# A change to a kernel

A Trainium2 kernel in raw Bass. Each change is traced through the code before it is run; then its result is given, and at the end why.

## The inputs

From the reference program:

~~~python
D_MODEL = 1024
BATCH = 1
SEQ = 256
DEPTH = 2
HEAD_DIM = 64
RET_HEADS = 4
FOX_HEADS = 4
RWKV_HEADS = 4
RET_W = RET_HEADS * HEAD_DIM
FOX_W = FOX_HEADS * HEAD_DIM
RWKV_W = RWKV_HEADS * HEAD_DIM
RET_CHUNK = 128
FOX_BLOCK = 128
ROPE_BASE = 10000.0
DECAY_LORA = 64
AAA_LORA = 64
GATE_LORA = 128
N_BRANCH = 3
D_FF = -(-(8 * D_MODEL) // (3 * 256)) * 256
NORM_EPS = 1e-6
RET_GN_EPS = 1e-5
RWKV_GN_EPS = 64e-5
RET_COLS = 4 * RET_W
FOX_COLS = 3 * FOX_W + FOX_HEADS
RWKV_COLS = 3 * RWKV_W + DECAY_LORA + AAA_LORA + GATE_LORA
GATE_COLS = N_BRANCH * D_MODEL
IN_COLS = RET_COLS + FOX_COLS + RWKV_COLS + GATE_COLS
GRID_W = 64
NQ_A = 4
NKV_A = 2
NQ_B = 4
NKV_B = 2
NH_C = 4
NQ_D = 4
NKV_D = 2
DIFF_DIM = HEAD_DIM // 2
BRANCH_W = 4 * HEAD_DIM
D_MIX = 4 * BRANCH_W
D_IN = (2 * NQ_A + 2 * NKV_A) * HEAD_DIM + (2 * NQ_B + 2 * NKV_B) * HEAD_DIM + 4 * NH_C * HEAD_DIM + (2 * NQ_D + 2 * NKV_D) * 2 * DIFF_DIM
Q_BLOCK = 128
WINDOW = 128
NA_KH = 8
NA_KW = 16
EPS = 1e-6
def setup_inputs(seed=0):
    out = dict(first_inputs(seed))
    for name, value in second_inputs(seed + 1).items():
        if name != "x":
            out[name + "_2"] = value
    return out
def setup_inputs(seed=0):
    import zlib
    import numpy as np
    out = dict(_drawn_inputs(seed))
    spreads = {}
    factors = {'ret_gn': 5.982,
     'fox_q_norm': 8.0,
     'fox_k_norm': 8.0,
     'rwkv_k_k': 8.0,
     'rwkv_k_a': 5.208,
     'rwkv_gn': 5.814,
     'norm_g_2': 6.055,
     'qn_a_2': 8.0,
     'kn_a_2': 8.0,
     'sink_b_2': 8.0,
     'rpb_c_2': 8.0,
     'lam_k1_2': 2.983,
     'lam_q2_2': 6.989,
     'lam_k2_2': 8.0,
     'subln_d_2': 8.0,
     'final_g_2': 2.783}
    for name, (base, spread) in spreads.items():
        noise = np.random.default_rng([zlib.crc32(name.encode()), seed]).standard_normal(out[name].shape)
        drawn = base * np.exp(spread * noise) if base else spread * noise
        out[name] = __import__('jax').numpy.asarray(drawn.astype(out[name].dtype))
    for name, factor in factors.items():
        out[name] = (out[name] * factor).astype(out[name].dtype)
    return out
~~~

## The kernel

This version passes the check below. Parts that the changes do not touch are left out, as marked.

~~~python
from contextlib import ExitStack
import numpy as np
import concourse.bass as bass
from concourse import mybir
F32 = mybir.dt.float32
F32R = mybir.dt.float32r
ALU = mybir.AluOpType
ACT = mybir.ActivationFunctionType
AX = mybir.AxisListType
P = 128
D = 1024
KT = D // P
S = 256
NT = S // P
DEPTH = 2
HD = 64
# ... lines 17 to 20 left out
FINAL = 3 * DEPTH
# ... lines 22 to 24 left out
RING = 6
# ... lines 26 to 49 left out
def constant_tables():
    i = np.arange(P)
# ... lines 52 to 58 stand in the diff
    t["tri"] = (j <= i[None]) * 1.0
    same = (j // CHUNK == i[None] // CHUNK)
# ... lines 61 to 103 left out
FFN_BASE = [SLOT1.count(s) for s in range(RING)]
GATE_ORDER = [8, 9, 10, 11, 4, 5, 6, 7, 0, 1, 2, 3]
# ... lines 106 to 113 stand in the diff
def put(ap, at, n):
    dims = [list(d) for d in ap.ap]
    dims.insert(at, [0, n])
    return bass.AP(tensor=ap.tensor, offset=ap.offset, ap=dims)
class Signal:
    def __init__(self, ctx, nc, name, per, step=1, credit=0):
        self.sem = ctx.enter_context(nc.semaphore(name)) if isinstance(name, str) else name
        self.per, self.step, self.credit = per, step, credit
    def after(self, layer, k):
        return self.sem, layer * (self.per * self.step) + (k + self.credit) * self.step
# ... lines 124 to 126 left out
def build(nc, x_in, w_in, w_fox, lora_w, p_all, w_out, w_gate_up, w_down, cols, vec1, mu, w_in2, w_out2,
          vec2, rpb, tables, out):
    with ExitStack() as ctx:
        def sb(name, shape):
            return ctx.enter_context(nc.sbuf_tensor(name, shape, F32))
        def sig(name, per, step=1, credit=0):
            return Signal(ctx, nc, name, per, step, credit)
        bank = [ctx.enter_context(nc.psum_tensor(f"bank{b}", [P, 512], F32)) for b in range(8)]
        x_at = -(-nc.sbuf_base // 32) * 32
        x = sb("x", [P, KT, S])
        h_high = ctx.enter_context(nc.sbuf_tensor("h_high", [P, KT, S], F32R))
# ... lines 138 to 140 left out
        ring = sb("ring", [P, RING, 2048])
        vec = sb("vec", [P, N_VEC1])
        yT = sb("yT", [P, 3, 2, S])
        lora = sb("lora", [P, 3, W4])
        w_f = sb("w_f", [P, KT, NH])
        gain = sb("gain", [P, FINAL + 1, KT])
# ... lines 147 to 149 left out
        small = sb("small", [P, 512])
        tab, at = {}, 0
        for n, w in TABLES.items():
# ... lines 153 to 159 stand in the diff
            return vec[:, VEC2[n][0]:VEC2[n][0] + VEC2[n][1]]
        rf = arena[:, 0:3584].rearrange("p (t c) -> p t c", t=NT)
# ... lines 162 to 170 left out
        fresh = scratch[:, 0:2048].rearrange("p (k s) -> p k s", k=KT)
        x_gained = scratch[:, 2048:4096].rearrange("p (k s) -> p k s", k=KT)
        squares = scratch[:, 10752:12800].rearrange("p (k s) -> p k s", k=KT)
        root = sb("root", [P, S])
# ... lines 175 to 183 left out
        high2 = [(*in_high, in_third), (in_high[0], in_third, in_high[1])]
        in_low = [nc.alloc_sbuf_tensor_at(f"in_low{i}", [P, KT, 256], F32R, offset=ring_at + 8192 * i) for i in range(4)]
        x_low = nc.alloc_sbuf_tensor_at("x_low", [P, KT, S], F32R, offset=x_at)
# ... lines 187 to 195 left out
        st = small[:, 16:512]
# ... lines 197 to 215 left out
        norms = Norm()
        in_hi = sig("in_high_done", 23)
        in_hi2 = goes_on(in_hi, G2)
        in_lo = sig("in_low_done", 23)
        in_lo2 = goes_on(in_lo, G2)
# ... lines 221 to 240 left out
        y_ready = sig("y_ready", 3)
        y_tp = sig("y_tp", 3)
        y_T = sig("y_T", 3)
# ... lines 244 to 260 left out
        fox = Att("fox", 4, 1)
        att = Att("att", 20, 4, fox)
# ... lines 263 to 326 left out
        x_ready = sig("x_ready", 4)
        b_full = goes_on(g_full, G2)
        b_out = goes_on(g_out, G2)
# ... lines 330 to 336 stand in the diff
        b_sink = sig("b_sink", 1)
        b_sinke = sig("b_sinke", 1)
        b_dss = sig("b_dss", 1)
# ... lines 340 to 344 left out
        rpb_in = sig("rpb_in", 1, 16)
# ... lines 346 to 352 stand in the diff
        r_qk = carve(5120, 2048)[0]
# ... lines 354 to 356 left out
        fx, f_sp, f_c = (st[:, 400 + 8 * i:408 + 8 * i].rearrange("p (t h) -> p t h", t=NT) for i in range(3))
        f_n = carve(10752, 1024)[0]
        f_qa, f_ka = (a.rearrange("p (t h c) -> p t h c", t=NT, h=NH) for a in carve(2048, 528, 528))
        r_eg, r_y = carve(3104, 512, 512)
# ... lines 361 to 364 left out
        a_y = carve(13824, 512)[0]
# ... lines 366 to 397 left out
        bias = carve(6656, 2048)[0].rearrange("p (t h s) -> p t h s", t=NT, h=NH)
        b_w = carve(8704, 1024)[0].rearrange("p (b c) -> p b c", b=2)
        b_eg_t = carve(9728, 512)[0]
        b_t2 = carve(10240, 512)[0]
# ... lines 402 to 411 left out
        def tile(ap):
            return ap.rearrange("o p n -> (o p) n")
        block = ctx.enter_context(nc.Block())
        @block.sync
        def _(sp):
            sp.dma_start(fresh[:, 0:4], x_in[:, 0:4]).then_inc(x_in_s.sem, 16)
            sp.dma_start(fresh[:, 4:8], x_in[:, 4:8]).then_inc(x_in_b.sem, 16)
            def load(signals, free, s, view, source):
                for f in free:
                    sp.wait_ge(*f)
                sp.dma_start(view, source).then_inc(signals[s].sem, 16)
# ... lines 423 to 426 left out
            for l in range(DEPTH):
                ll = slice(l, l + 1)
                for n in range(len(IN_STARTS)):
                    free = [g_full.after(l, n - 3)] if n >= 4 else [ffn_before(l, n)] if l else []
                    load(ring_in, free, SLOT1[n], ring[:, SLOT1[n], :], tile(w_in[ll, n]))
                    if n == 0:
                        sp.dma_start(w_f[:].rearrange("p k n -> p (k n)"), tile(w_fox[ll])).then_inc(wf_in.sem, 16)
                    if n == 3:
                        sp.dma_start(vec[:, 0:N_VEC1], vec1[ll].broadcast_to([P, N_VEC1])).then_inc(vec_in.sem, 16)
# ... lines 436 to 438 left out
                        sp.dma_start(w_mu, mu[ll].broadcast_to([P, 1024])).then_inc(mu_in.sem, 16)
# ... lines 440 to 458 left out
            for l in range(DEPTH):
                ll = slice(l, l + 1)
                for n in range(G2):
# ... lines 462 to 465 left out
                    load(ring_in2, free, SLOT2[n], ring[:, SLOT2[n], :], tile(w_in2[ll, n]))
                    if n == 4:
                        sp.wait_ge(*norms.summed.after(2 * DEPTH + l, 1))
                        sp.dma_start(vec[:, 0:N_VEC2], vec2[ll].broadcast_to([P, N_VEC2])).then_inc(vec2_in.sem, 16)
                    if n == 7:
                        sp.dma_start(bias_raw.rearrange("p t h r c -> p (t h r c)"), tile(rpb[ll])).then_inc(rpb_in.sem, 16)
# ... lines 472 to 481 stand in the diff
            def sum_squares(e):
                pe.wait_ge(*norms.folded.after(e, 1))
                for t in range(NT):
                    for c in range(2):
                        last = mm(bank[4][:, t * 4:t * 4 + 4], squares[:, c, t * P:(t + 1) * P], tab["ones"][:, 0:4],
                                  start=c == 0, stop=c == 1)
                last.then_inc(norms.summed.sem, 1)
            def spread_roots(e):
                pe.wait_ge(*norms.diag.after(SPREADS.index(e), 1))
                for t in range(NT):
                    last = mm(bank[5][:, t * P:(t + 1) * P], tab["ones"], diag[:, t, :], start=True, stop=True)
                last.then_inc(norms.spread.sem, 1)
# ... lines 494 to 501 left out
            def half_pair(n, t, e, l=None):
                w = [v[:].rearrange("p k n -> p (k n)").rearrange("p (k n) -> p k n", k=4) for v in split_operands(n, l)]
                for k in range(4):
                    c = n % 2 * 4 + k
                    if e is not None and n < 2 and t == 0 and k % 2 == 0:
                        pe.wait_ge(*norms.low.after(e, c // 2 + 1))
# ... lines 508 to 511 left out
            def group(l, g):
                pe.wait_ge(*in_lo.after(l, g + 1))
                if g >= 4 and g % 2 == 0:
                    pe.wait_ge(*g_out.after(l, g - 2))
                for t in range(NT):
                    if g < PAIRED1:
                        last = half_pair(g, t, 2 * l)
                    else:
                        last = token_major(split_operands(g), bank[g % 4][:, t * 256:(t + 1) * 256], t)
                last.then_inc(g_full.sem, 1)
            def fill(l, first, end):
                for n in range(first, end):
                    g, half, k2 = 11 + n // 4, n // 2 % 2, n % 2
                    if n % 4 == 0:
                        pe.wait_ge(*in_lo.after(l, g + 1))
# ... lines 527 to 570 left out
            def y_transposes(l, b, src, ready, k, done, to):
                pe.wait_ge(*ready.after(l, k))
                for c in range(2):
                    for t in range(NT):
                        last = tp(to[:, c * S + t * P:c * S + (t + 1) * P], src[:, t * W4 + c * P:t * W4 + (c + 1) * P], ident)
                last.then_inc(done.sem, 1)
# ... lines 577 to 591 left out
            def attention(l, a, i0, b0, items, comps, v, outputs_free=None, causal=False):
# ... lines 593 to 603 left out
                def weigh(h):
                    if comps == 1:
                        pe.wait_ge(*a.ex.after(l, i0 + h + 1))
# ... lines 607 to 630 left out
            def rw_difference(l):
                pe.wait_ge(*g_out.after(l, 4))
                pe.wait_ge(consts_in.sem, 16)
                pe.wait_ge(*norms.spread_out.after(2 * l, 1))
# ... lines 635 to 659 left out
            def rw_decay_sums(l):
# ... lines 661 to 664 left out
                for t in range(NT):
                    for h in range(NH):
                        c = (t * NH + h) * 4
                        last = mm(bank[6][0:HD, c:c + 4], w_lw[:, t * W4 + h * HD:t * W4 + (h + 1) * HD], tab["sel"],
                                  start=True, stop=True)
                last.then_inc(rw_fs.sem, 1)
# ... lines 671 to 677 stand in the diff
                    pe.wait_ge(*rt_hc.after(l, t))
                pe.sem_inc(passed.sem, 1)
                for h in range(NH):
                    b = bank[4 + h // 2]
                    c = (h % 2) * S
                    tp(b[0:HD, c:c + P], w_x[:, t, h, 0:HD], ident)
                    last = tp(b[0:HD, c + P:c + 2 * P], w_rt[:, t * W4 + h * HD:t * W4 + (h + 1) * HD], ident)
# ... lines 685 to 690 stand in the diff
            def rt_matrices(l, t):
                pe.wait_ge(*rt_T.after(l, 4 * t + 4))
# ... lines 693 to 798 left out
            def ffn(l):
# ... lines 800 to 832 left out
                pe.wait_ge(*norms.spread_out.after(e, 1))
# ... lines 834 to 843 left out
            for l in range(DEPTH):
# ... lines 845 to 885 left out
                values(2)
# ... lines 887 to 896 stand in the diff
                    fill(l, n, n + 1)
# ... lines 898 to 934 left out
            def piece(l, n, blocks=range(KT)):
# ... lines 936 to 963 left out
                if t == 0:
                    pe.wait_ge(*in_lo2.after(l, g + 1))
# ... lines 966 to 979 left out
            def rows(n, w=HD):
                return slice(n % (P // w) * w, n % (P // w) * w + w)
# ... lines 982 to 984 left out
            qk_c = z2[:, :, 1536:2048].rearrange("p t (h c) -> p t h c", c=HD)
# ... lines 986 to 992 stand in the diff
                piece(l, 10)
                scores, weigh, values = attention(l, att, 0, 0, shared, 1, lambda kt, h: z2[:, kt, 384 + h % 2 * HD:448 + h % 2 * HD])
# ... lines 995 to 1073 left out
                piece(l, 31)
                y_transposes(l, 3, a_y, b_mix, 4, b_mtp, bank[7])
# ... lines 1076 to 1083 stand in the diff
            def norm(e, source, save=None):
                for j in range(4):
                    act.wait_ge(*x_ready.after(e, j + 1))
# ... lines 1087 to 1094 stand in the diff
                    act.dma_start(x_kept, source).then_inc(save.sem, 16)
            def sums(e):
                act.wait_ge(*norms.summed.after(e, 1))
                f(sumsq, bank[4][:, 0:8].rearrange("p (t c) -> p t c", t=NT)[:, :, 0], ACT.Copy).then_inc(norms.sums.sem, 1)
            def scaled(to, source, scale):
# ... lines 1100 to 1102 left out
            def in_split2(l, n):
                act.wait_ge(*ring_in2[n % 4].after(l, n // 4 + 1))
                f(high2[l][n % 3][:], ring[:, n % 4, :].rearrange("p (k n) -> p k n", k=KT), ACT.Copy).then_inc(in_hi2.sem, 1)
            def in_split(l, n, slots, done):
                act.wait_ge(*slots[n % 4].after(l, n // 4 + 1))
                f(in_high[n % 2][:], ring[:, n % 4, :].rearrange("p (k n) -> p k n", k=KT), ACT.Copy).then_inc(done.sem, 1)
# ... lines 1109 to 1111 left out
            def group(l, g):
                act.wait_ge(*g_full.after(l, g + 1))
                if g < 11:
                    in_split(l, g + 2, ring_in, in_hi)
                if g == 0:
                    sums(2 * l)
                if g == 1:
                    act.wait_ge(*norms.root.after(2 * l, 1))
                b = bank[g % 4][:].rearrange("p (t c) -> p t c", t=2)
                if g < PAIRED1:
                    if g % 2:
                        to = rw[:, :, (g - 1) * 256:(g + 1) * 256] if g < 4 else rf[:, :, (g - 5) * 256:(g - 3) * 256]
                        for t in range(NT):
                            last = f(to[:, t], bank[(g - 1 + t) % 4][:], ACT.Copy, scale=rstd_x[:, t:t + 1])
                        last.then_inc(g_out.sem, 2)
                elif g < 11:
                    scaled(rf[:, :, (g - 4) * 256:(g - 3) * 256], b, rstd_x).then_inc(g_out.sem, 1)
                else:
                    m = 2 * GATE_ORDER[g - 11]
                    f(gate[:, m:m + 2, :], b, ACT.Copy).then_inc(g_out.sem, 1)
                if 11 <= g < 21:
                    in_split(l, g + 2, ring_in, in_hi)
                if g == 22:
                    fetch_x(l, x_saved, x_back)
            def gate_tanh(l, i):
                act.wait_ge(*gt_n.after(l, i + 1))
                g_ = gate[:, 16 - 8 * i:24 - 8 * i, :]
                f(g_, g_, ACT.Tanh, scale=0.5).then_inc(gt.sem, 1)
            def y_copy(l, b, tp_s, to, from_bank, done, scale=1.0):
                act.wait_ge(*tp_s.after(l, b + 1))
                f(to, from_bank[:].rearrange("p (c s) -> p c s", c=2), ACT.Copy, scale=scale).then_inc(done.sem, 1)
            def attention(l, a, i0, b0, comps, source, causal=False):
                def exps(n):
                    act.wait_ge(*a.mx.after(l, i0 + n + 1))
                    if n >= 2:
                        if comps == 1:
                            act.wait_ge(*a.tp.after(l, b0 + n - 1))
                        else:
                            act.wait_ge(*mixd.after(l, n // 2))
                    for t in range(NT):
                        i = (i0 + n) * 2 + t
                        c = seen(t, causal)
                        last = f(a_p[:, n % 2, c], source(n)[:, c], ACT.Exp,
                                 bias=nmax[:, i:i + 1], accum_out=psum_[:, i:i + 1])
                    last.then_inc(a.ex.sem, 1)
                def copy(h):
                    act.wait_ge(*a.tp.after(l, b0 + h + 1))
                    w = seen(1, causal).stop
                    f(a_pt[:, h % 2, 0:w], bank[6][:, 0:w], ACT.Copy).then_inc(a.pt.sem, 1)
                return exps, copy
            act.dma_start(table[:, 0:N_FIRST], tables[:, 0:N_FIRST]).then_inc(first_in.sem, 16)
            act.dma_start(gain[:], cols).then_inc(gains_in.sem, 16)
# ... lines 1164 to 1166 left out
            for l in range(DEPTH):
# ... lines 1168 to 1176 left out
                f(rows4(lo)[:, :, 2 * HD:W4], rw[:, :, 3 * W4 + 2 * HD:4 * W4], ACT.Tanh, scale=0.5).then_inc(rl_e.sem, 1)
# ... lines 1178 to 1181 left out
                f(w_lT[:, 2, :], bank[5][:, 0:S], ACT.Copy).then_inc(rl_T.sem, 1)
                group(l, 7)
                act.wait_ge(*rl_z.after(l, 2))
                f(w_lw_a, w_lw_a, ACT.Tanh, scale=0.5).then_inc(rl_ez.sem, 1)
                act.wait_ge(*rl_mm.after(l, 3))
                f(w_g, bank[4][:], ACT.Copy).then_inc(rl_g.sem, 1)
# ... lines 1188 to 1194 left out
                f(w_f3[0:HD, 0:32], bank[6][0:HD, 0:32], ACT.Copy).then_inc(rw_fc.sem, 1)
# ... lines 1196 to 1198 left out
                for a in range(2):
                    for t in range(NT):
                        act.wait_ge(*ret_tp.after(l, 2 * a + t + 1))
                        f(r_qkT[0:HD, a, :, t * P:(t + 1) * P], bank[4 + 2 * a + t][0:HD, :].rearrange("p (h s) -> p h s", h=NH),
                          ACT.Copy, scale=0.125 if a else 1.0).then_inc(ret_qk.sem, 1)
# ... lines 1204 to 1206 left out
                f(r_eg.rearrange("p (t c) -> p t c", t=NT), rf[:, :, 3 * W4:4 * W4], ACT.Tanh, scale=0.5).then_inc(ret_eg.sem, 1)
                act.drain()
                f(f_sp, f_sp, ACT.Ln, bias=one_col).then_inc(fox_sp.sem, 1)
# ... lines 1210 to 1221 left out
                group(l, 12)
                exps(2)
                copy(1)
                exps(3)
# ... lines 1226 to 1234 stand in the diff
                        f(m_art[0:HD, 2 * h2:2 * h2 + 2, :], bank[4 + h2][0:HD, :].rearrange("p (h c) -> p h c", h=2), ACT.Copy)\
                            .then_inc(rt_T.sem, 1)
                    for i, m in enumerate((m_bT, m_kT)):
# ... lines 1238 to 1243 stand in the diff
                        group(l, 17)
                    else:
                        group(l, 19)
                        group(l, 20)
# ... lines 1248 to 1255 left out
                    f(m_tz, bank[5][:].rearrange("p (h c) -> p h c", h=NH), ACT.Copy).then_inc(rt_txc.sem, 1)
# ... lines 1257 to 1260 left out
                def high(part, it, half, use, used=None, pair=None):
# ... lines 1262 to 1264 left out
                    f(w_split[part if pair is None else pair][:, 0, :], ring[:, 3 * half + part, :], ACT.Copy).then_inc(w_hi[part].sem, 1)
# ... lines 1266 to 1299 left out
            def next_high(l, g):
                act.wait_ge(*b_full.after(l, g + 1))
                in_split2(l, g + 3)
# ... lines 1303 to 1307 left out
            def gate_sigmoid(l, c0):
                e = b_eg_t.rearrange("p (t c) -> p t c", t=NT)
                f(e, z2[:, :, c0:c0 + W4], ACT.Tanh, scale=0.5).then_inc(b_eg.sem, 1)
            qs = HD ** -0.5
            for l in range(DEPTH):
# ... lines 1313 to 1316 left out
                act.wait_ge(*norms.root.after(2 * DEPTH + l, 1))
# ... lines 1318 to 1320 left out
                f(st[:, 200:202], st[:, 200:202], ACT.Exp).then_inc(b_lame.sem, 1)
# ... lines 1322 to 1332 left out
                gate_sigmoid(l, 512)
# ... lines 1334 to 1342 stand in the diff
                exps(1)
                y_copy(l, 0, b_mtp, mixT[0], bank[7], b_mT, 0.5)
                copy(0)
                next_high(l, 7)
# ... lines 1347 to 1353 left out
                f(st[:, 204:212], st[:, 204:212], ACT.Exp).then_inc(b_sinke.sem, 1)
# ... lines 1355 to 1375 left out
                exps, copy = attention(l, att, 12, 12, 2, lambda n: bank[4 + n % 2])
                exps(0)
                exps(1)
                y_copy(l, 2, b_mtp, mixT[2], bank[7], b_mT, 0.5)
# ... lines 1380 to 1403 stand in the diff
            stt, rec = nc.vector.scalar_tensor_tensor, nc.vector.reciprocal
            fence = dve.drain
            def norm(e, add, source, low):
                def low_part(j):
                    dve.wait_ge(*norms.high.after(e, j + 1))
                    for k in (2 * j, 2 * j + 1):
                        last = stt(low[:, k, :], source[:, k, :], gain[:, e, k:k + 1], h_high[:, k, :].bitcast(F32),
                                   ALU.mult, ALU.subtract)
                    last.then_inc(norms.low.sem, 1)
                for j in range(4):
                    add(j)
                    if j and low is not None:
                        low_part(j - 1)
                if low is not None:
                    low_part(3)
            def fold(e):
                dve.wait_ge(*norms.sq.after(e, 2))
                tt(squares[:, 0:2, :], squares[:, 0:2, :], squares[:, 2:4, :], ALU.add)
                dve.wait_ge(*norms.sq.after(e, 4))
                tt(squares[:, 4:6, :], squares[:, 4:6, :], squares[:, 6:8, :], ALU.add)
                fence()
                tt(squares[:, 0:2, :], squares[:, 0:2, :], squares[:, 4:6, :], ALU.add).then_inc(norms.folded.sem, 1)
            def diagonal(e):
                dve.wait_ge(*norms.root.after(e, 1))
                for t in range(NT):
                    last = ts(diag[:, t, :], ident, rstd_x[:, t:t + 1], None, ALU.mult)
                last.then_inc(norms.diag.sem, 1)
            def spread(e):
                dve.wait_ge(*norms.spread.after(SPREADS.index(e), 1))
                cp(root[:], bank[5][:, 0:S]).then_inc(norms.spread_out.sem, 1)
                fence()
            def in_split2(l, n):
# ... lines 1436 to 1441 stand in the diff
                   ALU.subtract).then_inc(low.sem, 1)
            def rope(dst, t1, t2, src, heads, name, half):
                c, s = (tab[f"rope_{name}_{k}"].rearrange("p (t c) -> p t c", t=NT) for k in "cs")
                tt(t1, src, put(c, 2, heads), ALU.mult)
# ... lines 1446 to 1455 left out
            def head_sums(sq, src, out_):
                tt(sq, src, src, ALU.mult)
                fence()
                return red(out_, sq, AX.X, ALU.add)
            def centre(dst, src, n, mean):
                red(mean, src, AX.X, ALU.add)
                fence()
                ts(mean, mean, 1.0 / HD, None, ALU.mult)
# ... lines 1464 to 1470 stand in the diff
                    src = bank[4 + n % 2][:]
                    w = seen(1, causal).stop
                    if mask is not None:
                        if n >= 2:
                            dve.wait_ge(*a.ex.after(l, i - 1))
                        shaped = [v if causal else v.rearrange("p (t s) -> p t s", t=NT) for v in (a_s[:, n % 2, 0:w], src[:, 0:w])]
                        tt(*shaped, mask(n), ALU.add)
                        fence()
                        src = a_s[:, n % 2, :]
                    m = nmax[:, 2 * i:2 * i + 2]
                    if causal:
                        for t in range(NT):
                            last = red(m[:, t:t + 1], src[:, seen(t, causal)], AX.X, ALU.max, negate=True)
                        last.then_inc(a.mx.sem, 1)
                    src = src.rearrange("p (t s) -> p t s", t=NT)
                    if not sink and not causal:
                        red(m, src, AX.X, ALU.max, negate=True).then_inc(a.mx.sem, 1)
                    elif sink:
                        red(m, src, AX.X, ALU.max)
# ... lines 1490 to 1495 stand in the diff
                    if n in between:
                        between[n]()
# ... lines 1498 to 1522 left out
            def arrived(j):
                dve.wait_ge(*(x_in_s, x_in_b)[j // 2].after(0, 1))
                nc.vector.memset(stats[:, 100 + j:101 + j], 0.0).then_inc(x_ready.sem, 1)
# ... lines 1526 to 1529 left out
            for l in range(DEPTH):
                fold(2 * l)
                dve.wait_ge(*wf_in.after(l, 1))
                tt(w_f[:], w_f[:], put(gain[:, 2 * l, :], 2, NH), ALU.mult).then_inc(f_gain.sem, 1)
# ... lines 1534 to 1585 left out
                ts(w_lw, w_lw, -0.5 * LOG_DECAY, -0.5 * LOG_DECAY, ALU.mult, ALU.add).then_inc(rw_lw.sem, 1)
# ... lines 1587 to 1602 left out
                tt(w_t1, bank[5][:], w_lw, ALU.subtract).then_inc(rw_cx.sem, 1)
# ... lines 1604 to 1619 left out
                head_sums(heads(rows4(f_n)), heads(fq), st[:, 0:16].rearrange("p (t h) -> p t h", t=NT)).then_inc(fox_ss.sem, 1)
# ... lines 1621 to 1625 left out
                stt(f_sp, fx, 0.0, f_sp, ALU.min, ALU.subtract).then_inc(fox_lf.sem, 1)
# ... lines 1627 to 1634 left out
                y8, c8 = bank[4][:].rearrange("p (g c) -> p g c", c=HD), r_c.rearrange("p (g c) -> p g c", c=HD)
# ... lines 1636 to 1639 left out
                ts(f_ka[:, :, :, HD:HD + 1], c_sum, -1.0, None, ALU.mult).then_inc(fox_aug.sem, 1)
                head_sums(r_y.rearrange("p (g c) -> p g c", c=HD), c8, st[:, 32:40]).then_inc(ret_var.sem, 1)
                in_split(l, 12, in_hi, in_lo)
                in_split(l, 13, in_hi, in_lo)
                def ret_end():
# ... lines 1645 to 1647 left out
                    tt(rows4(r_eg), rows4(r_eg), put(v1("ret_gn"), 1, NT), ALU.mult)
                    dve.wait_ge(*ret_rstd.after(l, 1))
# ... lines 1650 to 1657 stand in the diff
                def four(ap):
                    return ap.rearrange("p (h c) -> p h c", h=NH)
                def gate_scale(l, i):
                    dve.wait_ge(*g_out.after(l, 15 + 4 * i))
                    g_ = gate[:, 16 - 8 * i:24 - 8 * i, :]
                    tt(g_, g_, put(root[:], 1, 8), ALU.mult).then_inc(gt_n.sem, 1)
# ... lines 1664 to 1677 left out
                    fence()
                    tt(acc if i == 1 else mT[:, 2 * f2:2 * f2 + 2, :], acc, m, ALU.add).then_inc(mg_out.sem, 1)
# ... lines 1680 to 1686 stand in the diff
                    dve.wait_ge(*rt_a.after(l, t + 1))
                    tt(m_t, four(bank[4][:]), put(lev[0], 1, NH), ALU.mult)
                    fence()
                    tt(m_tt, mats[:, :, S:S + P], put(tab["lev0t"], 1, NH), ALU.mult)
# ... lines 1691 to 1696 stand in the diff
                        if v in slots[t]:
                            slots[t][v]()
# ... lines 1699 to 1715 left out
                    tt(m_g[0:HD].rearrange("p h (c v) -> p (h c) v", c=2), bank[4][0:HD, :].rearrange("p (g v) -> p g v", v=HD),
                       put(ident[0:HD, 0:HD], 1, 8), ALU.add).then_inc(rt_gc.sem, 1)
                    dve.wait_ge(*rt_h.after(l, t + 1))
                    cp(m_h[0:HD], bank[5][0:HD, :].rearrange("p (h c v) -> p h c v", h=NH, c=2)).then_inc(rt_hc.sem, 1)
                    fence()
                    def state(n, source):
                        tt(m_s[0:HD, n], source, put(w_fe[0:HD, n], 2, HD), ALU.mult).then_inc(rt_s.sem, 1)
# ... lines 1723 to 1746 left out
                    head_sums(c4, y4, r4).then_inc(rt_ysq.sem, 1)
# ... lines 1748 to 1758 left out
                    if t == 1:
                        last.then_inc(y_ready.sem, 1)
# ... lines 1761 to 1773 left out
                def ff_silu(it, half):
# ... lines 1775 to 1784 left out
                    tt(a_split[half][:, 1, :], t_, a_split[half][:, 0, :].bitcast(F32), ALU.subtract).then_inc(ff_act.sem, 1)
# ... lines 1786 to 1788 left out
                def mixed(j):
# ... lines 1790 to 1792 left out
                    last.then_inc(x_ready.sem, 1)
# ... lines 1794 to 1817 left out
                for n in range(2):
                    if l + 1 < DEPTH:
                        in_split(l + 1, n, in_hi, in_lo)
                    else:
                        in_split(0, n, in_hi2, in_lo2)
                def fed(j):
                    dve.wait_ge(*ff_end.after(l, j + 1))
                    k = slice(2 * j, 2 * j + 2)
                    tt(fresh[:, k, :], x[:, k, :], bank[4 + j][:].rearrange("p (f s) -> p f s", f=2), ALU.add)\
# ... lines 1827 to 1834 stand in the diff
                def silu_gate(l, n, c0):
                    dve.wait_ge(*b_eg.after(l, n))
                    stt(rows4(b_eg_t), rows4(b_eg_t), 1.0, z2[:, :, c0:c0 + W4], ALU.add, ALU.mult)
                def gated():
                    fence()
                    tt(a_y, a_y, b_eg_t, ALU.mult).then_inc(b_mix.sem, 1)
# ... lines 1841 to 1843 left out
                head_sums(q_t1, qk6(0), a12).then_inc(b_ss.sem, 1)
                dve.wait_ge(*vec2_in.after(l, 1))
                q0, k0 = VEC2["lam_q1"][0], VEC2["lam_k1"][0]
                tt(st[:, 260:324], vec[:, q0:q0 + 64], vec[:, k0:k0 + 64], ALU.mult)
                fence()
                red(st[:, 200:202], st[:, 260:324].rearrange("p (a c) -> p a c", a=2), AX.X, ALU.add).then_inc(b_lam.sem, 1)
# ... lines 1850 to 1862 left out
                in_split2(l, 8)
                silu_gate(l, 1, 512)
                dve.wait_ge(*b_lame.after(l, 1))
# ... lines 1866 to 1877 stand in the diff
                   put(v2("sink"), 2, NT), ALU.add).then_inc(b_sink.sem, 1)
                in_split2(l, 11)
                silu_gate(l, 2, 1280)
                dve.wait_ge(*b_sinke.after(l, 1))
                dve.wait_ge(*att.y.after(l, 2))
# ... lines 1883 to 1887 left out
                attention(l, att, 8, 4, 1, lambda n: bias[:, :, n, :], splits={1: lambda l: in_split2(l, 12)})
                dve.wait_ge(*b_out.after(l, 12))
                rope(q_rot, q_t1, q_t2, qk6(2560), 6, "half", 16).then_inc(b_rot.sem, 1)
                silu_gate(l, 3, 2304)
# ... lines 1892 to 1911 stand in the diff
                    dve.wait_ge(*wo2_end.after(l, j + 1))
# ... lines 1913 to 1928 stand in the diff
                n = sums.shape[1]
                pool.sem_inc(passed.sem, 1)
                if scale is not None:
                    nc.gpsimd.tensor_scalar(sums, sums, scale, bias, ALU.mult, ALU.add)
                    pool.drain()
                nc.gpsimd.tensor_tensor(out_, sums, minus_half.broadcast_to([P, n]), ALU.pow).then_inc(done.sem, 1)
            def norm(e):
                pool.wait_ge(*norms.sums.after(e, 1))
                inverse_root(rstd_x, sumsq, 1.0 / D, 1e-6, norms.root)
# ... lines 1938 to 1967 left out
            for l in range(DEPTH):
                pool.wait_ge(consts_in.sem, 16)
                pool.wait_ge(*b_ss.after(l, 1))
                inverse_root(st[:, 112:124], st[:, 100:112], 1.0 / HD, 1e-6, b_rs)
                pool.wait_ge(*rpb_in.after(l, 1))
                for t in range(NT):
                    nc.gpsimd.tensor_tensor(bias[:, t].rearrange("p h (r c) -> p h r c", r=4), bias_raw[:, t],
# ... lines 1975 to 1981 stand in the diff
    a = {n: np.asarray(v) for n, v in inputs.items()}
    def flat(names, widths):
        return np.concatenate([a[n].reshape(DEPTH, w) for n, w in zip(names, widths)], axis=1)
    lora_w = np.zeros((DEPTH, 3, P, W4), np.float32)
    for i, n in enumerate(("rwkv_w2", "rwkv_a2", "rwkv_g2")):
# ... lines 1987 to 1993 left out
        return np.concatenate([np.stack(halves, axis=1), by_columns(w, starts[paired:])], axis=1)
# ... lines 1995 to 1997 left out
    for first, step, n in ((0, 2, "mix_norm"), (1, 2, "ffn_norm"), (2 * DEPTH, 1, "norm_g_2")):
# ... lines 1999 to 2040 left out
~~~

## The check

Each version is built for the chip and then run in the instruction-level simulator with its race detector on. The run must end, and the outputs must be finite and agree with the reference within bounds. A version can fail by a data race, a semaphore race, a deadlock, NaN or inf, wrong values, a read of memory that it has not written, or a refusal by the build. The simulator fills memory that was never written with NaN and refuses most reads of bytes that still belong to an earlier tile. The race detector takes semaphore waits and drains, with what follows from them, as order. Queue order serves between TensorE's matmuls and transposes, except in the row-tile case below; on another engine it does not order a compute instruction's write after an earlier compute instruction's read, whatever the distance. It also counts as data races, when nothing orders them, two engines on one PSUM bank and 32-partition quadrant, reads included; two matmuls from different row tiles of one tiling mode into one bank and quadrant; and two Pool instructions in which different Q7 cores both read or both write the same 16 partitions, the cores being counted from each operand's start partition. A wait on an engine's compute instruction covers its earlier compute instructions. Most reads of SBUF or PSUM bytes last written under another tensor's name are refused, padding included.

## Change 1, to the kernel above

~~~diff
--- before.py
+++ after.py
@@ -52,7 +52,7 @@
     j = i[:, None]
     t = {}
     t["ident"] = np.eye(P)
-    t["eps"] = np.tile(np.array([1.0, -0.5]), (P, 1))
+    t["eps"] = np.tile(np.array([1.0, -0.5, 1e-6]), (P, 1))
     t["ones"] = np.ones((P, P))
     t["dshift"] = (j == i[None] - 1) * 1.0 - (j == i[None])
     t["carry"] = (j == P - 1) * (i[None] == 0) * 1.0
@@ -106,8 +106,9 @@
 IN_STARTS = [RWKV0 + 256 * g for g in range(4)] + [256 * g for g in range(7)] + [GATE0 + 256 * m for m in GATE_ORDER]
 TABLES = {n: v.shape[1] for n, v in constant_tables().items()}
 N_TABLES = sum(TABLES.values())
-SPREADS = [*range(2 * DEPTH), FINAL]
+SPREADS = [*range(2 * DEPTH)]
 PAIRED1, PAIRED2 = 10, 12
+OUT_PIECES = ((0, 3), (3, 6), (6, 8))
 N_FIRST = TABLES["ident"] + TABLES["eps"] + TABLES["ones"]
 def seen(t, causal):
     return (slice(0, P), slice(P, P + S))[t] if causal else slice(t * S, t * S + S)
@@ -153,7 +154,7 @@
             tab[n] = table[:, at:at + w]
             at += w
         ident = tab["ident"]
-        one_col, minus_half = (tab["eps"][:, i:i + 1] for i in range(2))
+        one_col, minus_half, eps6 = (tab["eps"][:, i:i + 1] for i in range(3))
         def v1(n):
             return vec[:, VEC1[n][0]:VEC1[n][0] + VEC1[n][1]]
         def v2(n):
@@ -330,7 +331,7 @@
         b_ss = sig("b_ss", 1)
         b_rs = sig("b_rs", 1)
         b_lam = sig("b_lam", 1)
-        b_lame = sig("b_lame", 1)
+        b_lame = sig("b_act", 2)
         b_rot = sig("b_rot", 3)
         b_tp = sig("b_tp", 8)
         b_qk = sig("b_qk", 8)
@@ -346,7 +347,7 @@
         bias_ok = sig("bias_ok", 2)
         wo2 = sig("wo2_full", 3)
         wo2_end = goes_on(ff_end, 4)
-        fin = sig("fin", 2)
+        fin = sig("fin", 3)
         passed = sig("passed", 0)
         out_done = sig("out_done", 0, 16)
         r_t1, r_rot, r_t2 = (a.rearrange("p (t c) -> p t c", t=NT) for a in carve(10752, 1024, 1024, 1024))
@@ -472,10 +473,10 @@
                 for q, n in enumerate((10, 11, 12, 12)):
                     s = SLOT2[G2 + q]
                     load(ring_in2, [b_full.after(l, n)], s, ring[:, s, :], tile(w_out2[ll, q]))
-            for i in range(2):
+            for i, (k0, k1) in enumerate(OUT_PIECES):
                 sp.wait_ge(*fin.after(0, i + 1))
-                sp.dma_start(out[:, 4 * i:4 * i + 4], squares[:, 4 * i:4 * i + 4]).then_inc(out_done.sem, 16)
-            sp.wait_ge(out_done.sem, 32)
+                sp.dma_start(out[:, k0:k1], squares[:, k0:k1]).then_inc(out_done.sem, 16)
+            sp.wait_ge(out_done.sem, 48)
         @block.tensor
         def _(pe):
             mm, tp = nc.tensor.matmul, nc.tensor.transpose
@@ -671,7 +672,7 @@
             def rt_transposes(l, t):
                 if t == 0:
                     pe.wait_ge(*rw_pre.after(l, 1))
-                    pe.wait_ge(*y_T.after(l, 2))
+                    pe.wait_ge(*y_ready.after(l, 2))
                 else:
                     pe.wait_ge(*rt_ysq.after(l, t))
                     pe.wait_ge(*rt_s.after(l, 2))
@@ -685,6 +686,8 @@
                     if h % 2:
                         last.then_inc(rt_tp.sem, 1)
                 for i, s in enumerate((w_bt, w_kt)):
+                    if t == 0:
+                        pe.wait_ge(*y_T.after(l, i + 1))
                     for h in range(NH):
                         last = tp(bank[6 + i][0:HD, h * P:(h + 1) * P], s[:, t * W4 + h * HD:t * W4 + (h + 1) * HD], ident)
                     last.then_inc(rt_tp.sem, 1)
@@ -887,10 +890,10 @@
                 weigh(3)
                 fill(l, 13, 14)
                 values(3)
-                y_transposes(l, 0, r_y, y_ready, 1, y_tp, bank[4])
+                y_transposes(l, 0, r_y, y_ready, 1, y_tp, bank[6])
                 fill(l, 14, 15)
-                y_transposes(l, 1, a_y, y_ready, 2, y_tp, bank[5])
                 fill(l, 15, 16)
+                y_transposes(l, 1, a_y, y_ready, 2, y_tp, bank[7])
                 for t in range(NT):
                     n = 16 + 17 * t
                     rt_transposes(l, t)
@@ -986,7 +989,7 @@
             for l in range(DEPTH):
                 for n in range(10):
                     piece(l, n)
-                    if n == 3:
+                    if n == 4:
                         sum_squares(2 * DEPTH + l)
                 rotated = [head_pairs(q_rot, 0, 4), head_pairs(q_rot, 4, 2)]
                 turn(l, 0, rotated, b_rot, 1)
@@ -1076,8 +1079,11 @@
                 pe.wait_ge(*b_mT.after(l, 4))
                 piece(l, 32)
                 piece(l, 33)
-            sum_squares(FINAL)
-            spread_roots(FINAL)
+            for j in range(4):
+                pe.wait_ge(*norms.sq.after(FINAL, j + 1))
+                for c in (2 * j, 2 * j + 1):
+                    last = mm(bank[4][:, 0:S], tab["ones"], squares[:, c, :], start=c == 0, stop=c == KT - 1)
+            last.then_inc(norms.summed.sem, 1)
         @block.scalar
         def _(act):
             f = nc.scalar.activation
@@ -1087,8 +1093,7 @@
                     if e == 0 and j == 0:
                         act.wait_ge(gains_in.sem, 16)
                     for k in (2 * j, 2 * j + 1):
-                        to = x_gained[:, k, :] if e == FINAL else h_high[:, k, :]
-                        last = f(to, source[:, k, :], ACT.Copy, scale=gain[:, e, k:k + 1])
+                        last = f(h_high[:, k, :], source[:, k, :], ACT.Copy, scale=gain[:, e, k:k + 1])
                     last.then_inc(norms.high.sem, 1)
                     f(squares[:, 2 * j:2 * j + 2, :], source[:, 2 * j:2 * j + 2, :], ACT.Square).then_inc(norms.sq.sem, 1)
                 if save is not None:
@@ -1226,9 +1231,8 @@
                 copy(2)
                 group(l, 13)
                 copy(3)
-                y_copy(l, 0, y_tp, yT[:, 0], bank[4], y_T, 0.25)
-                y_copy(l, 1, y_tp, yT[:, 1], bank[5], y_T, 0.5)
-                group(l, 14)
+                y_copy(l, 0, y_tp, yT[:, 0], bank[6], y_T, 0.25)
+                y_copy(l, 1, y_tp, yT[:, 1], bank[7], y_T, 0.5)
                 for t in range(NT):
                     for h2 in range(2):
                         act.wait_ge(*rt_tp.after(l, 4 * t + h2 + 1))
@@ -1238,6 +1242,7 @@
                         act.wait_ge(*rt_tp.after(l, 4 * t + 3 + i))
                         f(m[0:HD], bank[6 + i][0:HD, :].rearrange("p (h c) -> p h c", h=NH), ACT.Copy).then_inc(rt_T.sem, 1)
                     if t == 0:
+                        group(l, 14)
                         group(l, 15)
                         gate_tanh(l, 0)
                         group(l, 16)
@@ -1334,9 +1339,9 @@
                 next_high(l, 5)
                 exps(3)
                 copy(2)
-                next_high(l, 6)
                 copy(3)
                 turned(l, 2, 256, qs)
+                next_high(l, 6)
                 pair_out(l, 6)
                 exps, copy = attention(l, att, 4, 4, 1, lambda n: a_s[:, n % 2, :])
                 exps(0)
@@ -1380,24 +1385,30 @@
                 exps(2)
                 exps(3)
                 copy(0)
+                if l + 1 < DEPTH:
+                    in_split2(l + 1, 0)
                 exps(4)
                 exps(5)
                 copy(1)
                 gate_sigmoid(l, 3072)
+                if l + 1 < DEPTH:
+                    in_split2(l + 1, 1)
                 exps(6)
                 exps(7)
                 copy(2)
-                if l + 1 < DEPTH:
-                    in_split2(l + 1, 0)
                 copy(3)
-                if l + 1 < DEPTH:
-                    in_split2(l + 1, 1)
+                act.wait_ge(*att.y.after(l, 4))
+                f(b_t2, bank[7][:], ACT.Square).then_inc(b_lame.sem, 1)
                 y_copy(l, 3, b_mtp, mixT[3], bank[7], b_mT, 0.5)
                 if l + 1 < DEPTH:
                     norm(2 * DEPTH + l + 1, fresh, x_saved2)
                 else:
-                    norm(FINAL, fresh)
-                    sums(FINAL)
+                    f(small[:, 9:10], eps6, ACT.Sqrt)
+                    for j in range(4):
+                        act.wait_ge(*x_ready.after(FINAL, j + 1))
+                        f(squares[:, 2 * j:2 * j + 2, :], fresh[:, 2 * j:2 * j + 2, :], ACT.Square).then_inc(norms.sq.sem, 1)
+                    act.wait_ge(*norms.summed.after(FINAL, 1))
+                    f(root[:], bank[4][:, 0:S], ACT.Sqrt, scale=1.0 / D, bias=eps6).then_inc(norms.root.sem, 1)
         @block.vector
         def _(dve):
             tt, ts, cp, red = nc.vector.tensor_tensor, nc.vector.tensor_scalar, nc.vector.tensor_copy, nc.vector.tensor_reduce
@@ -1436,6 +1447,13 @@
                 dve.wait_ge(*in_hi2.after(l, n + 1))
                 tt(in_low[n % 4][:], ring[:, n % 4, :].rearrange("p (k n) -> p k n", k=KT), high2[l][n % 3][:].bitcast(F32),
                    ALU.subtract).then_inc(in_lo2.sem, 1)
+            def half_split2(l, n, half):
+                dve.wait_ge(*in_hi2.after(l, n + 1))
+                k = slice(4 * half, 4 * half + 4)
+                last = tt(in_low[n % 4][:, k, :], ring[:, n % 4, :].rearrange("p (k n) -> p k n", k=KT)[:, k, :],
+                          high2[l][n % 3][:, k, :].bitcast(F32), ALU.subtract)
+                if half:
+                    last.then_inc(in_lo2.sem, 1)
             def in_split(l, n, high, low):
                 dve.wait_ge(*high.after(l, n + 1))
                 tt(in_low[n % 4][:], ring[:, n % 4, :].rearrange("p (k n) -> p k n", k=KT), in_high[n % 2][:].bitcast(F32),
@@ -1464,7 +1482,7 @@
                 fence()
                 tt(dst, src, put(mean, 2, HD), ALU.subtract)
                 fence()
-            def attention(l, a, i0, n_items, comps, mask, sink=False, splits={}, between={}, causal=False):
+            def attention(l, a, i0, n_items, comps, mask, sink=False, splits={}, between={}, causal=False, mixing={}):
                 for n in range(n_items):
                     i = i0 + n
                     dve.wait_ge(*a.sc.after(l, i + 1))
@@ -1490,6 +1508,8 @@
                         fence()
                         ts(m, m, v2("sink")[:, n:n + 1], -1.0, ALU.max, ALU.mult).then_inc(a.mx.sem, 1)
                     if comps == 2 and n % 2:
+                        if n in mixing:
+                            mixing[n](l)
                         mix_pair(l, a, n // 2)
                     if n in splits:
                         splits[n](l)
@@ -1650,8 +1670,8 @@
                     tt(c8, c8, put(st[:, 40:48], 2, HD), ALU.mult)
                     fence()
                     tt(r_y, r_c, r_eg, ALU.mult).then_inc(y_ready.sem, 1)
-                attention(l, fox, 0, 4, 1, lambda n: tab["causal"], causal=True, splits={1: lambda l: in_split(l, 14, in_hi, in_lo)},
-                          between={1: ret_end})
+                attention(l, fox, 0, 4, 1, lambda n: tab["causal"], causal=True, splits={3: lambda l: in_split(l, 14, in_hi, in_lo)},
+                          between={3: ret_end})
                 dve.wait_ge(*fox.y.after(l, 1))
                 normalise(psum_[:, 0:8]).then_inc(y_ready.sem, 1)
                 in_split(l, 15, in_hi, in_lo)
@@ -1680,7 +1700,8 @@
                 slots = ({1: lambda: gate_scale(l, 0), 2: lambda: in_split(l, 17, in_hi, in_lo), 4: lambda: in_split(l, 18, in_hi, in_lo)},
                          {1: lambda: in_split(l, 21, in_hi, in_lo), 2: lambda: gate_scale(l, 1), 3: lambda: in_split(l, 22, in_hi, in_lo)})
                 for t in range(NT):
-                    in_split(l, 16 + 4 * t, in_hi, in_lo)
+                    if t == 1:
+                        in_split(l, 20, in_hi, in_lo)
                     for h in range(NH):
                         dve.wait_ge(*rt_mat.after(l, 4 * t + h + 1))
                         tt(mats[:, h, :], bank[4 + h][:], tab["rmask"], ALU.mult).then_inc(rt_msk.sem, 1)
@@ -1691,6 +1712,8 @@
                     fence()
                     tt(m_t, m_t, put(ident, 1, NH), ALU.add)
                     tt(m_tt, m_tt, put(ident, 1, NH), ALU.add).then_inc(rt_t0.sem, 1)
+                    if t == 0:
+                        in_split(l, 16, in_hi, in_lo)
                     for v in range(1, LEVELS):
                         dve.wait_ge(*rt_p.after(l, 5 * t + v))
                         tt(m_p, four(bank[5][:]), put(lev[v], 1, NH), ALU.mult).then_inc(rt_pc.sem, 1)
@@ -1827,8 +1850,9 @@
                         .then_inc(x_ready.sem, 1)
                 norm(2 * l + 2, fed, fresh, x_low)
             for l in range(DEPTH):
+                in_split2(l, 2)
                 fold(2 * DEPTH + l)
-                for n in range(2, 5):
+                for n in range(3, 5):
                     in_split2(l, n)
                 def qk6(c0):
                     return z2[:, :, c0:c0 + 384].rearrange("p t (h c) -> p t h c", c=HD)
@@ -1866,12 +1890,11 @@
                 tt(nlam, st[:, 201:202], st[:, 200:201], ALU.subtract)
                 fence()
                 tt(nlam, nlam, v2("lam_init"), ALU.subtract)
-                in_split2(l, 9)
                 dve.wait_ge(*att.y.after(l, 1))
                 normalise(psum_[:, 0:8])
                 gated()
                 window = tab["window"].rearrange("p (t s) -> p t s", t=NT)
-                attention(l, att, 4, 4, 1, lambda n: window, sink=True, splits={1: lambda l: in_split2(l, 10)})
+                attention(l, att, 4, 4, 1, lambda n: window, sink=True, splits={1: lambda l: in_split2(l, 9), 3: lambda l: in_split2(l, 10)})
                 fence()
                 s8 = st[:, 204:212]
                 tt(s8.rearrange("p (h t) -> p h t", t=NT), nmax[:, 8:16].rearrange("p (h t) -> p h t", t=NT),
@@ -1892,20 +1915,20 @@
                 dve.wait_ge(*att.y.after(l, 3))
                 normalise(psum_[:, 16:24])
                 gated()
-                attention(l, att, 12, 8, 2, None)
+                ahead = l + 1 < DEPTH
+                attention(l, att, 12, 8, 2, None,
+                          splits={3: lambda l: half_split2(l + 1, 0, 0), 5: lambda l: half_split2(l + 1, 1, 0)} if ahead else {},
+                          mixing={5: lambda l: half_split2(l + 1, 0, 1), 7: lambda l: half_split2(l + 1, 1, 1)} if ahead else {})
                 silu_gate(l, 4, 3072)
-                if l + 1 < DEPTH:
-                    for n in range(2):
-                        in_split2(l + 1, n)
+                fence()
+                g8 = b_eg_t.rearrange("p (g c) -> p g c", c=HD)
+                tt(g8, g8, put(st[:, 330:394], 1, 8), ALU.mult)
                 dve.wait_ge(*att.y.after(l, 4))
-                cp(a_y, bank[7][:])
-                fence()
-                y8, t8 = a_y.rearrange("p (g c) -> p g c", c=HD), b_t2.rearrange("p (g c) -> p g c", c=HD)
-                head_sums(t8, y8, st[:, 228:236]).then_inc(b_dss.sem, 1)
+                y8, t8, o8 = (v.rearrange("p (g c) -> p g c", c=HD) for v in (a_y, b_t2, bank[7][:]))
+                dve.wait_ge(*b_lame.after(l, 2))
+                red(st[:, 228:236], t8, AX.X, ALU.add).then_inc(b_dss.sem, 1)
                 dve.wait_ge(*b_drs.after(l, 1))
-                tt(y8, y8, put(st[:, 236:244], 2, HD), ALU.mult)
-                fence()
-                tt(y8, y8, put(st[:, 330:394], 1, 8), ALU.mult)
+                tt(y8, o8, put(st[:, 236:244], 2, HD), ALU.mult)
                 gated()
                 dve.wait_ge(*x_back2.after(l, 1))
                 def mixed2(j):
@@ -1913,16 +1936,18 @@
                     k = slice(2 * j, 2 * j + 2)
                     tt(fresh[:, k, :], x[:, k, :], bank[j][:].rearrange("p (f s) -> p f s", f=2), ALU.add)\
                         .then_inc(x_ready.sem, 1)
-                norm(2 * DEPTH + l + 1, mixed2, fresh, x_low if l + 1 < DEPTH else None)
-            fold(FINAL)
-            diagonal(FINAL)
-            dve.wait_ge(*norms.spread.after(SPREADS.index(FINAL), 1))
-            dve.wait_ge(*norms.high.after(FINAL, 4))
-            cp(root[:], bank[5][:, 0:S])
+                if l + 1 < DEPTH:
+                    norm(2 * DEPTH + l + 1, mixed2, fresh, x_low)
+            for j in range(4):
+                mixed2(j)
+                fence()
+                for k in (2 * j, 2 * j + 1):
+                    ts(x_gained[:, k, :], fresh[:, k, :], gain[:, FINAL, k:k + 1], None, ALU.mult)
+            dve.wait_ge(*norms.root.after(FINAL, 1))
+            rec(root[:], root[:])
             fence()
-            for i in range(2):
-                k = slice(4 * i, 4 * i + 4)
-                tt(squares[:, k, :], x_gained[:, k, :], put(root[:], 1, 4), ALU.mult).then_inc(fin.sem, 1)
+            for k0, k1 in OUT_PIECES:
+                tt(squares[:, k0:k1, :], x_gained[:, k0:k1, :], put(root[:], 1, k1 - k0), ALU.mult).then_inc(fin.sem, 1)
         @block.gpsimd
         def _(pool):
             def inverse_root(out_, sums, scale, bias, done):
@@ -1975,7 +2000,8 @@
                                             put(near[:, t], 1, NH), ALU.add).then_inc(bias_ok.sem, 1)
                 pool.wait_ge(*b_dss.after(l, 1))
                 inverse_root(st[:, 236:244], st[:, 228:236], 1.0 / HD, 1e-6, b_drs)
-                norm(2 * DEPTH + l + 1)
+                if l + 1 < DEPTH:
+                    norm(2 * DEPTH + l + 1)
 def kernel(**inputs):
     import concourse.bacc as bacc
     from concourse.bass_utils import run_bass_kernel_spmd
~~~

### Trace

1. Hunks in order.
- `eps` gains a third column, 1e-6. `SPREADS` loses `FINAL`; `OUT_PIECES` is new; `eps6` is new.
- `b_lame` becomes two per layer; `fin` becomes three.
- Output goes in three DMAs of `squares`, with `out_done` at 48.
- `rt_transposes(t=0)` waits `y_ready` 2, then `y_T` 1 and 2 before banks 6 and 7. The y transposes move from banks 4/5 to 6/7, and Act's copies follow.
- `sum_squares(2 * DEPTH + l)` moves after piece 4.
- The final norm: PE sums `squares` into bank 4 with `ones`, Act takes the root into `root`, DVE takes the reciprocal. `x_gained` is written by DVE.
- Act: `group(l, 14)`, `next_high(l, 6)` and the `in_split2(l + 1, ...)` calls move, and a `Square` of bank 7 into `b_t2` is added.
- DVE: `half_split2` and `mixing` are new; splits 14, 16, 9, 10, `ret_end` and layer-2 split 2 move; the subln tail is reordered.
- Pool: the FINAL norm is dropped.

2. Table. The dict order is `ident`, `eps`, `ones`; `N_FIRST` takes all three widths, now 128+3+128, and `TABLES` is derived from the arrays. `range(3)` matches three columns. The growth is 4 bytes a partition. `eps6` is an fp32 [P,1] slice, legal as an activation input or bias, and Act already read the neighbouring `one_col` as a bias. Closed.

3. Does the final norm count right? FINAL is 6. The DEPTH-related norms 0 to 5 give `summed` = 6; the new matmul chain adds one, and Act waits `summed.after(FINAL,1)` = 7. `sq` is awaited at 25 to 28, which Act's four squares supply. `folded`, `high`, `sums`, `diag` and `spread` receive no FINAL increment, and the printed waits on them for FINAL are all removed. `root`: Pool gives 1 to 6, Act gives 7. Act waited for root 6 at l=1 before its own increment, so the two incrementing engines are ordered, and DVE's wait for 7 has one way to be met.

4. Values: `ones` as stationary gives each output partition the column sum over 128 partitions; c = 0..7 with `start` only at 0 covers 1024 features, 256 fp32 columns in one bank. sqrt(sum/1024 + 1e-6), then `rec`, is the required factor. `x_gained` is fresh times gain, one fence after `mixed2(j)`. The fence after `rec` covers both operands of the products.

5. Is bank 4 free for that chain? Its last readers are Act's exps and DVE's max. Act's squares follow its exps on its own stream and wait `x_ready`, which DVE raises after its maxima; PE waits those squares. No conflict. Act's bank 4 read follows `summed`.

6. WAR on `squares`, `root`, `x_gained`. DVE overwrites `squares` after root 7, hence after all PE reads. `root` was last used in the first half, ordered through `x_ready`. `x_gained[0:2]` is written after `wo2_end` 1, whose PE chain waited `b_mT` 4 from Act; Act's old write had the same gate. `small[:, 9:10]` is written after `b_mT` 4's copy, which follows `b_mix` 4, so any DVE reader before that is ordered; DVE's later code names only x, fresh, gain, x_gained, root, squares and banks 0 to 3. Output slices 0:3, 3:6, 6:8 match `fin` 1, 2, 3 and 3×16 = 48.

7. y transposes. Bank 6 held transposed probabilities; Act's copy 3 must precede `values(3)`, and the transpose follows that in PE order. Bank 7 held fox's output; `y_ready` 2 comes from `normalise`, after DVE read it. Then banks 4/5 in `rt_transposes`: the fox scores were read by DVE before `y_ready` 2, and the masked items are exponentiated from `a_s`. Banks 6 and 7 wait `y_T` 1 and 2, each raised by the matching `y_copy`. Act's copies wait `y_tp` 1 and 2, already issued. No cycle.

8. Split 14 now at n=3. Act's `in_split(l,14)` is in `group(l,12)`, before `exps(2)`. DVE reaches item 3 once `scores(3)` is done. PE's fill 12 needs this split; its place is left out, but `weigh(3)` and fill 13 come after `values(2)`, so fill 12 is late. The relative place of `scores(3)` is not printed. `ret_end` at n=3 still precedes the `fox.y` wait, and `y_ready` 1 is needed only after `values(3)`.

9. `group(l,14)` after `rt_T`. DVE split 16 waits `in_hi` 17, from that group. DVE now does it after `rt_t0`, which needs `rt_T` 4, raised before the group. PE fill 20 (g = 16) needs it. If fill 20 stood before the PE work that yields `rt_a` 1, this would hang. Fill 16 follows the transposes; 17 fills spread over t=0 and those lines are left out. `gate_scale(l,0)` at v=1 needs `g_out` 15, from group 14, and `gate_tanh` comes after on Act: consistent.

10. `sum_squares` after piece 4. Does piece 4 wait on an output that needs the root? Pieces run to 33 and `if t == 0: ... in_lo2.after(l, g + 1)` shows that a piece is one t of a group: D_IN is 3328, 13 groups, 26 pieces, plus 8. Piece 4 is g=2, t=0, needing `in_lo2` 3 only. DVE's `in_split2(l, 2)` stands before `fold`, exactly for this. It needs Act's split 2, whose line is left out. Bank 2 was last read by `mixed2` on DVE, earlier than that split.

11. `next_high(l,6)` supplies split 9 and waits `b_full` 7 (piece 13). DVE does low 9 after item 5 and low 10 after item 7. `next_high(l,7)`, after `copy(0)` of the second attention, waits piece 15. The exact PE lines are left out; nothing printed closes a cycle.

12. `half_split2` ahead. Act's split (l+1,0) follows `exps(3)`, `copy(0)`; it overwrites `in_high[0]`, last used by g=12 (12%3=0). The g=12 output must exist before `gate_sigmoid(l,3072)`, and no output copy is printed between `exps(0)` and it, so PE finished g=12 before. Item trips: n=3 half 0 of split 0, n=5 half 1 of it (mixing, increments), then `mix_pair`, then half 0 of split 1; n=7 half 1. `in_lo2` gets one increment per split, in order. Act's split 1 follows `copy(1)`, which needs `mixd` 2 from n=3, so DVE at n=5 can wait for it. `exps(6)` needs `mixd` 3, raised before that wait. No cycle. The free condition for loading (l+1,1) is left out.

13. `Square`. Act waits `att.y` 4, writes `b_t2`, raises `b_act` to 2l+2; DVE waits that, reduces, and later reads bank 7 itself, so the two readers do not overlap. PE rewrites bank 7 only after `b_mix` 4. `b_t2` (10240:10752) and `squares` (from 10752) do not overlap. The gain moved onto `b_eg_t` has a fence on each side; the product is the same.

14. Weighing: no fault is met on the printed lines. The remaining risk is a hang through unseen PE placement in steps 8, 9, 11 or 12. The riskiest new access is the final chain's write of bank 4, closed by `pe.wait_ge(*norms.sq.after(FINAL, j + 1))`. The forecast is a pass.

Verdict before the run: it passes the check (chance of passing: 77 in 100).

### Result

The version passed the check. It also gave the right result on a Trainium2 chip.

## Why change 1 passed

A near version was refused by the build:

~~~text
AssertionError: tensor_tensor: in0 and in1 cannot both be in PSUM; an instruction reads at most one non-scalar input from PSUM (copy one to SBUF first)
  line 2061, in kernel: build(nc, *aps, out)
  line 1410, in build: @block.vector
  line 1926, in _: head_sums(t8, o8, st[:, 228:236]).then_inc(b_dss.sem, 1)
  line 1473, in head_sums: tt(sq, src, src, ALU.mult)
~~~

From that version to this one:

~~~diff
--- before.py
+++ after.py
@@ -332,5 +332,5 @@
         b_rs = sig("b_rs", 1)
         b_lam = sig("b_lam", 1)
-        b_lame = sig("b_lame", 1)
+        b_lame = sig("b_act", 2)
         b_rot = sig("b_rot", 3)
         b_tp = sig("b_tp", 8)
@@ -1398,4 +1398,6 @@
                 copy(2)
                 copy(3)
+                act.wait_ge(*att.y.after(l, 4))
+                f(b_t2, bank[7][:], ACT.Square).then_inc(b_lame.sem, 1)
                 y_copy(l, 3, b_mtp, mixT[3], bank[7], b_mT, 0.5)
                 if l + 1 < DEPTH:
@@ -1924,5 +1926,6 @@
                 dve.wait_ge(*att.y.after(l, 4))
                 y8, t8, o8 = (v.rearrange("p (g c) -> p g c", c=HD) for v in (a_y, b_t2, bank[7][:]))
-                head_sums(t8, o8, st[:, 228:236]).then_inc(b_dss.sem, 1)
+                dve.wait_ge(*b_lame.after(l, 2))
+                red(st[:, 228:236], t8, AX.X, ALU.add).then_inc(b_dss.sem, 1)
                 dve.wait_ge(*b_drs.after(l, 1))
                 tt(y8, o8, put(st[:, 236:244], 2, HD), ALU.mult)
~~~

The subln tail of the last attention is where the change could most easily have broken. The kernel before it copied the bank first, `cp(a_y, bank[7][:])`, so `head_sums` squared SBUF data. The change drops that copy and keeps `o8` as a view of `bank[7]`.

The near version called `head_sums(t8, o8, st[:, 228:236])`. Inside it, `tt(sq, src, src, ALU.mult)` names the same PSUM view as both inputs. The message refuses this: "in0 and in1 cannot both be in PSUM". The PSUM page of the Trainium skill gives the chip's side: a VectorE instruction takes at most one tensor input from PSUM, and a second is read as zeros with no error. The near version was not run on a chip.

Here Act squares with one PSUM input, `f(b_t2, bank[7][:], ACT.Square)`, and DVE reduces `t8` from SBUF. The later `tt(y8, o8, put(st[:, 236:244], 2, HD), ALU.mult)` has one PSUM input; its other is in `st`, SBUF.

The new cross-engine edge is ordered too. Act raises `b_act` to 2l+2 and `dve.wait_ge(*b_lame.after(l, 2))` waits for exactly that. So `b_t2` is written before the reduce, and Act's read of bank 7 ends before DVE's, which the check's bank and quadrant rule needs.

The trace in hindsight. Step 13 comes nearest to the decisive place. It orders Act's `Square` before DVE's reduce and its read of bank 7, but it never tests how many PSUM inputs a VectorE instruction takes, the rule the near version broke. One sentence of step 10 holds for l=1 only: at l=0 no `mixed2` has run before piece 4, so bank 2's last reader there is an earlier one that the trace does not name. The result does not turn on it.

Steps 8, 9, 11 and 12 left doubts on unprinted lines: the places of PE's scores and fills, and the free condition for loading split (l+1, 1). Step 10 also rested on Act's unprinted split 2, and step 12 inferred the end of g=12 from the absence of a printed output copy. The simulator pass shows that this build has no deadlock or reported race at those places. The chip run gave the right result.

To carry over. When a change drops a PSUM-to-SBUF copy before VectorE work, count the PSUM tensor inputs of every instruction that now reads the bank, inside helpers such as `head_sums` too, and check the wait that keeps a second engine's read of that bank apart.
